# A change to a kernel

A Trainium2 kernel in Tile. Each change is traced through the code before it is run; then its result is given, and at the end why.

## The inputs

From the reference program:

~~~python
D_MODEL = 2048
BATCH = 1
SEQ = 256
DEPTH = 1
N_MIXERS = 4
MEM_LEN = 256
RMS_EPS = 1e-6
NEG = -1e30
BIG = 1e30
SSD_EXPAND = 2
SSD_D_INNER = SSD_EXPAND * D_MODEL
SSD_HEAD_DIM = 64
SSD_N_HEADS = SSD_D_INNER // SSD_HEAD_DIM
SSD_N_GROUPS = 8
SSD_HPG = SSD_N_HEADS // SSD_N_GROUPS
SSD_D_STATE = 128
SSD_CONV = 4
SSD_CHUNK = 128
SSD_CONV_DIM = SSD_D_INNER + 2 * SSD_N_GROUPS * SSD_D_STATE
SSD_IN_DIM = SSD_D_INNER + SSD_CONV_DIM + SSD_N_HEADS
NSA_HEAD_DIM = 128
NSA_N_HEADS = D_MODEL // NSA_HEAD_DIM
NSA_KV_GROUPS = 4
NSA_HPG = NSA_N_HEADS // NSA_KV_GROUPS
NSA_KV_DIM = NSA_KV_GROUPS * NSA_HEAD_DIM
NSA_CMP_BLOCK = 32
NSA_CMP_STRIDE = 16
NSA_CMP_HIDDEN = 256
NSA_SLC_BLOCK = 64
NSA_TOPK = 16
NSA_N_LOCAL = 2
NSA_WINDOW = 512
NSA_Q_BLOCK = 64
NSA_WIN_Q_BLOCK = 128
NSA_IN_DIM = NSA_N_HEADS * NSA_HEAD_DIM + 6 * NSA_KV_DIM + 3 * NSA_N_HEADS
SGU_CHUNK = 128
SGU_WIDTH = 2 * D_MODEL
SGU_GROUPS = 8
SGU_GROUP_DIM = SGU_WIDTH // SGU_GROUPS
XA_HEADS = 4
def setup_inputs(seed=0):
    out = dict(first_inputs(seed))
    for name, value in second_inputs(seed + 1).items():
        if name != "x":
            out[name + "_2"] = value
    return out
def setup_inputs(seed=0):
    import zlib
    import numpy as np
    out = dict(_drawn_inputs(seed))
    spreads = {}
    factors = {'ffn_conv_b': 3.42,
     'kv_norm_g_2': 8.0,
     'fgate_b_2': 64.0,
     'norm1_g_2': 5.354,
     'norm2_g_2': 8.0,
     'conv_b_2': 8.0,
     'final_g_2': 7.958}
    for name, (base, spread) in spreads.items():
        noise = np.random.default_rng([zlib.crc32(name.encode()), seed]).standard_normal(out[name].shape)
        drawn = base * np.exp(spread * noise) if base else spread * noise
        out[name] = __import__('jax').numpy.asarray(drawn.astype(out[name].dtype))
    for name, factor in factors.items():
        out[name] = (out[name] * factor).astype(out[name].dtype)
    return out
~~~

## The kernel

This version passes the check below. Parts that the changes do not touch are left out, as marked.

~~~python
import math
from contextlib import ExitStack
import concourse.bass as bass
import concourse.tile as tile
from concourse import mybir
from concourse._compat import with_exitstack
F32 = mybir.dt.float32
F32R = mybir.dt.float32r
I32 = mybir.dt.int32
AF = mybir.ActivationFunctionType
ALU = mybir.AluOpType
AX = mybir.AxisListType
PSUM = bass.MemoryType.PSUM
P = 128
T = 256
D = 2048
KD = D // P
SLAB = 1024
BPS = SLAB // P
KCM = 8
EPS = 1e-6
NEG = -1e30
SSD_INNER = 4096
SSD_G = 8
SSD_H = 64
SSD_DIN = SSD_INNER + 2 * 1024
FFN_H = 5632
NF = FFN_H // P
N_BUCKETS = 32
MAX_DISTANCE = 128
def _cols(c0, n=P):
    return [(c0, n, 0)]
def outer(kt, n):
    return [(k, j) for k in range(kt) for j in range(n)]
def staggered(ks, n, tail=4):
    head, last = ks[: len(ks) - tail], ks[len(ks) - tail :]
    return [(k, j) for k in head for j in range(n)] + [(k, j) for j in range(n) for k in last]
OUT = (range(0, 5), range(5, 11), range(11, 16))
MIX_ORDER = [8, 9, 10, 11] + list(range(8)) + [12, 13, 14, 15]
def make_plan():
    plan = []
    def add(name, src, chunks, order):
        plan.append((name, src, chunks, order))
    def add_out(pre, src, ks, tail):
        for i, r in enumerate(OUT):
            add(f"{pre}{i}", src, [_cols(c * P) for c in r], staggered(ks, len(r), tail))
    B0, C0, X0 = SSD_INNER + 4096, SSD_INNER + 5120, SSD_INNER
    dt_cols = [(SSD_INNER + SSD_DIN, SSD_H, 0)]
    add("s0", "ssd_w_in", [dt_cols, _cols(B0), _cols(C0), _cols(X0)], outer(KD, 4))
    for g in range(SSD_G):
        for j in range(0 if g else 1, 4):
            add(f"xs{g}_{j}", "ssd_w_in", [_cols(X0 + (4 * g + j) * P)], outer(KD, 1))
        if g:
            add(f"B{g}", "ssd_w_in", [_cols(B0 + g * P)], outer(KD, 1))
            add(f"C{g}", "ssd_w_in", [_cols(C0 + g * P)], outer(KD, 1))
        for j in range(4):
            add(f"z{g}_{j}", "ssd_w_in", [_cols((4 * g + j) * P)], outer(KD, 1))
    add_out("so", "ssd_w_out", list(range(32)), 4)
    add("xk", "xa_w_kv", [_cols(h * P) for h in range(4)], outer(KD, 4))
    add("xq", "xa_w_q", [_cols(h * P) for h in range(4)], outer(KD, 4))
    for i, r in enumerate(((0, 1), (2, 3))):
        add(f"xv{i}", "xa_w_kv", [_cols(512 + c * P) for c in r], outer(KD, 2))
    add_out("xo", "xa_w_o", list(range(4)), 0)
    def ffn(pre, up, down):
        add(f"{pre}up0", up, [_cols(0), _cols(FFN_H), _cols(P), _cols(FFN_H + P)], outer(KD, 4))
        for c in range(2, NF):
            add(f"{pre}g{c}", up, [_cols(c * P)], outer(KD, 1))
            add(f"{pre}v{c}", up, [_cols(FFN_H + c * P)], outer(KD, 1))
        add_out(f"{pre}dn", down, list(range(NF)), 4)
    ffn("f", "ffn_w_up", "ffn_w_down")
    aq, akv, aiq = 0, 1024, 1280
    aik = 2304
    aiw, bq, bk, bv, bf = aik + 64, aik + 80, aik + 80 + 1024, aik + 80 + 2048, aik + 80 + 3072
    misc = [(aik, 64, 0), (aiw, 16, 64), (bf, 8, 96)]
    add("kv", "w_in_2", [_cols(akv), _cols(akv + P), misc, _cols(bk)], outer(KD, 4))
    for c in range(2):
        add(f"bv{c}", "w_in_2", [_cols(bv + (4 * c + j) * P) for j in range(4)], outer(KD, 4))
    for c in range(8):
        add(f"iq{c}", "w_in_2", [_cols(aiq + c * P)], outer(KD, 1))
    for h in range(8):
        add(f"uk{h}", "w_uk", [_cols(h * P)], outer(2, 1))
    for c in range(2):
        add(f"uv{c}", "w_uv", [_cols((4 * c + j) * P) for j in range(4)], outer(2, 4))
    for i in MIX_ORDER:
        if i >= 8:
            if i > 8:
                add(f"bk{i - 8}", "w_in_2", [_cols(bk + (i - 8) * P)], outer(KD, 1))
            add(f"bq{i - 8}", "w_in_2", [_cols(bq + (i - 8) * P)], outer(KD, 1))
        else:
            add(f"aq{i}", "w_in_2", [_cols(aq + i * P)], outer(KD, 1))
    add_out("wo", "w_o_2", MIX_ORDER, 4)
    ffn("s", "w_up_2", "w_down_2")
    return plan
PLAN = make_plan()
NBLK = sum(len(g[3]) for g in PLAN)
NSLAB = -(-NBLK // BPS)
PCOLS = {}
_n = 0
for _name, _w in (
    [(k, KD) for k in ("gpre0", "gpre1", "gpre2", "gpost0", "gpost1", "gpost2", "gmem",
                       "n1", "n2", "fin")]
    + [("scw", 4 * 48), ("scb", 48), ("sD", 32), ("sng", 32),
       ("fcw", 3 * 88), ("fcb", 88), ("gcw", 3 * 88), ("gcb", 88), ("kvg", 2), ("fgb", 8)]
):
    PCOLS[_name] = (_n, _w)
    _n += _w
NPAR = _n
@with_exitstack
def net(ctx: ExitStack, tc: tile.TileContext, A: dict, out: bass.AP, out_tm: bass.AP):
    nc = tc.nc
    V, S, G, TE = nc.vector, nc.scalar, nc.gpsimd, nc.tensor
    per = ctx.enter_context(tc.tile_pool(name="per", bufs=1, side="left"))
    dram = ctx.enter_context(tc.tile_pool(name="dram", bufs=1, space=bass.MemoryType.DRAM))
    top = ctx.enter_context(tc.tile_pool(name="top", bufs=1, side="right"))
    top.tile([P, 8], F32, tag="top", name="top")
    psum = ctx.enter_context(tc.tile_pool(name="psum", bufs=1, space=PSUM))
    banks = {}
    def psum_banks(acc):
        banks.update(acc=list(range(acc)), sm=list(range(acc, 8)))
    def bank(kind):
        b = banks[kind].pop(0)
        banks[kind].append(b)
        return psum.tile([P, 512], F32, tag=f"b{b}", name=kind, bufs=1)
    def acc_ps():
        return bank("acc")
    def sm_ps():
        return bank("sm")
    psum_banks(5)
    cst = per.tile([P, 4, P], F32, tag="cst", name="cst")
    par = per.tile([P, NPAR], F32, tag="par", name="par")
    ident, upper, later, causal = (cst[:, i, :] for i in range(4))
    ones = per.tile([P, P], F32, tag="ones", name="ones")
    def pc(name, i, rows=slice(0, P)):
        c0, w = PCOLS[name]
        assert i < w
        return par[rows, c0 + i : c0 + i + 1]
    raws, slabs = [], []
    LOADS, splits = 4, [4]
    ahead = {}
    pos = [0]
    gi = [0]
    def next_block(n=1):
        b = pos[0]
        pos[0] += n
        s, o = divmod(b, BPS)
        assert o + n <= BPS
        while len(raws) <= min(s + LOADS, NSLAB - 1):
            i = len(raws)
            raws.append(per.tile([P, SLAB], F32, tag="raw", name=f"raw{i}", bufs=5))
            if i in ahead:
                ahead[i]()
            step = SLAB // 2 if i == 0 else SLAB
            for c in range(0, SLAB, step):
                nc.sync.dma_start(raws[i][:, c : c + step], A["w"][i][:, c : c + step])
        while len(slabs) <= min(s + splits[0], NSLAB - 1):
            i = len(slabs)
            sp = per.tile([P, 2, SLAB], F32R, tag="split", name=f"sp{i}", bufs=5)
            step = SLAB // 2 if i == 0 else SLAB
            for c in range(0, SLAB, step):
                sl = slice(c, c + step)
                S.activation(sp[:, 0, sl], raws[i][:, sl], AF.Copy)
                V.tensor_tensor(sp[:, 1, sl], raws[i][:, sl], sp[:, 0, sl], op=ALU.subtract)
            slabs.append(sp)
            if i == 0:
                per.tile([P, 8], F32, tag="pad", name="pad")
        sp = slabs[s]
        return sp[:, 0, o * P : (o + n) * P], sp[:, 1, o * P : (o + n) * P]
    waiting = []
    def after(n, fn):
        waiting.append((pos[0] + n, fn))
    def due():
        while any(w[0] <= pos[0] for w in waiting):
            waiting.pop(min(range(len(waiting)), key=lambda i: waiting[i][0]))[1]()
    def take(name):
        g = PLAN[gi[0]]
        assert g[0] == name, (g[0], name)
        gi[0] += 1
        return len(g[2]), g[3]
    def proj(name, act, evac, mid=None, each=None, wide=True, early=0, delay=0):
        n, order = take(name)
        ps, left = {}, {}
        for k, j in order:
            left[j] = left.get(j, 0) + 1
        last = {j: left[j] for j in left}
        done, seen = [], set()
        rows = list(dict.fromkeys(k for k, _ in order))
        for k, j in order:
            i = rows.index(k)
            for r in rows[i : i + 1 + early] if early else ():
                act(r)
            hi, lo = next_block()
            a = act(k)
            if each is not None and k not in seen:
                each(k)
            seen.add(k)
            if j not in ps:
                ps[j] = acc_ps()
            first = left[j] == last[j]
            left[j] -= 1
            if wide:
                TE.matmul(ps[j], hi, a.rearrange("p a t -> p (a t)"), start=first, stop=False)
            else:
                for c in range(2):
                    TE.matmul(ps[j][:, :T], hi, a[:, c], start=first and c == 0, stop=False)
            TE.matmul(ps[j][:, :T], lo, a[:, 0], start=False, stop=left[j] == 0)
            due()
            if left[j] == 0:
                if mid is None:
                    evac(j, ps[j])
                else:
                    done.append(j)
        if mid is not None:
            finish = mid()
            def rest():
                finish()
                for j in done:
                    evac(j, ps[j])
            if delay:
                after(delay, rest)
            else:
                rest()
    def total(ps, rows=None, dst=None):
        b = per.tile([P, T], F32, tag="tb", name="tb", bufs=3)
        S.activation(b, ps[:, T:], AF.Copy)
        if dst is None:
            dst = per.tile([P, T], F32, tag="ts", name="ts", bufs=3)
        V.tensor_tensor(dst, ps[:, :T], b, op=ALU.add)
        if rows is not None:
            V.tensor_tensor(dst, dst, rows, op=ALU.mult)
        return dst
    def times(ps, rows):
        dst = per.tile([P, T], F32, tag="ts", name="ts", bufs=3)
        V.tensor_tensor(dst, ps[:, :T], rows, op=ALU.mult)
        return dst
    def proj_tm(name, act, evac):
        n, order = take(name)
        kt = order[-1][0] + 1
        ps = [acc_ps(), acc_ps()]
        for k in range(kt):
            hi, lo = next_block(n)
            a = act(k)
            for t in range(2):
                sl = slice(t * P, (t + 1) * P)
                TE.matmul(ps[t][:, : n * P], a[:, 0, sl], hi, start=k == 0, stop=False)
                TE.matmul(ps[t][:, : n * P], a[:, 0, sl], lo, start=False, stop=False)
                TE.matmul(ps[t][:, : n * P], a[:, 1, sl], hi, start=False, stop=k == kt - 1)
            due()
        for t in range(2):
            evac(t, ps[t][:, : n * P])
    def keep_warm(n, lhs, rhs):
        p = sm_ps()
        for _ in range(n):
            TE.matmul(p[:, : rhs.shape[-1]], lhs, rhs, start=True, stop=True)
    def row(name, bufs=3):
        return per.tile([P, T], F32, tag="row", name=name, bufs=bufs)
    def rstd_ps(sq, dim, eps, name, warm=(0, 0)):
        ps = sm_ps()
        for i, q in enumerate(sq):
            for t in range(2):
                TE.matmul(ps[:, t : t + 1], q[:, t * P : (t + 1) * P], ones[:, 0:1],
                          start=i == 0 and t == 0, stop=i == len(sq) - 1 and t == 1)
        if warm[0]:
            keep_warm(warm[0], ones, sq[-1][:, :P])
        def c2(n):
            return per.tile([P, 2], F32, tag=n, name=f"{name}_{n}", bufs=2)
        v, hv, y, t = c2("r_v"), c2("r_hv"), c2("r_y"), c2("r_t")
        V.tensor_scalar(v, ps[:, 0:2], 1.0 / dim, eps, op0=ALU.mult, op1=ALU.add)
        V.tensor_scalar(y.bitcast(I32), v.bitcast(I32), -0.5, float(0x5F3759DF),
                        op0=ALU.mult, op1=ALU.add)
        V.tensor_scalar(hv, v, -0.5, None, op0=ALU.mult)
        for _ in range(3):
            for i in range(2):
                c = slice(i, i + 1)
                V.scalar_tensor_tensor(t[:, c], y[:, c], hv[:, c], y[:, c],
                                       op0=ALU.mult, op1=ALU.mult)
            V.scalar_tensor_tensor(y, t, 1.5, y, op0=ALU.add, op1=ALU.mult)
        p2 = sm_ps()
        for i in range(2):
            TE.transpose(p2[:, i * P : (i + 1) * P], y[:, i : i + 1].broadcast_to([P, P]), ident)
        if warm[1]:
            keep_warm(warm[1], y[:, 0:1].broadcast_to([P, P]), ones)
        return y, p2[:, :T]
    def rstd(sq, dim, eps, name):
        y, ps = rstd_ps(sq, dim, eps, name)
        return y, to_row(ps, name)
    def to_row(ps, name):
        r = row(f"{name}_row")
        S.activation(r, ps, AF.Copy)
        return r
    def split(dst, src, gain=None):
        if gain is None:
            S.activation(dst[:, 0], src, AF.Copy)
            V.tensor_tensor(dst[:, 1], src, dst[:, 0], op=ALU.subtract)
        else:
            S.activation(dst[:, 0], src, AF.Copy, scale=gain)
            V.scalar_tensor_tensor(dst[:, 1], src, gain, dst[:, 0], op0=ALU.mult, op1=ALU.subtract)
    def htile(name):
        return per.tile([P, 2, T], F32R, tag="h", name=name, bufs=16)
    def fly(name):
        return per.tile([P, 2, T], F32R, tag="fly", name=name, bufs=6)
    class Squares:
        def __init__(self, name, n, alone=2):
            self.n, self.alone, self.i = n, alone, 0
            self.acc = [per.tile([P, T], F32, tag="sqa", name=f"{name}{c}", bufs=3)
                        for c in range(2)]
            self.tiles = list(self.acc) if n > 2 else []
        def add(self, src):
            i = self.i
            self.i += 1
            if i < 2 and self.n > 2:
                S.activation(self.acc[i], src, AF.Square)
                return
            q = per.tile([P, T], F32, tag="sq", name="sq", bufs=3)
            S.activation(q, src, AF.Square)
            if i >= self.n - self.alone:
                self.tiles.append(q)
            else:
                a = self.acc[i % 2]
                V.tensor_tensor(a, a, q, op=ALU.add)
        def rstd(self, *args):
            return rstd(self.sums(), *args)
        def sums(self):
            assert self.i == self.n
            return self.tiles
    def parts(tiles):
        return lambda k: tiles[k]
    def onfly(src, gain=None):
        have = {}
        def act(k):
            if k not in have:
                have[k] = fly(f"fly{k}")
                split(have[k], src(k), None if gain is None else gain(k))
            return have[k]
        return act
    yg_stack, ssd_stack = ExitStack(), ExitStack()
    sp = ssd_stack.enter_context(
        tc.tile_pool(name="ssd", bufs=1, side="left", reuse_waits="tile"))
    dta = sp.tile([P, 2, SSD_H], F32, tag="dta", name="dta")
    xin_stack = ExitStack()
    xin = xin_stack.enter_context(tc.tile_pool(name="xin", bufs=1, side="right"))
    x0 = [xin.tile([P, 2, T], F32, tag=f"x{i}", name=f"x{i}") for i in range(8)]
    assert PCOLS["gpre0"][0] == 0
    nc.sync.dma_start(par[:, :KD], A["par"][:, :KD])
    for i in range(8):
        ahead[i] = lambda i=i: nc.sync.dma_start(x0[i], A["x"][:, 2 * i : 2 * i + 2, :])
    V.memset(ones, 1.0)
    keep_warm(12, ones, ones)
    warm = per.tile([P, 1], F32, tag="warm", name="warm")
    S.activation(warm, ones[:, :1], AF.Tanh)
    ahead[8] = lambda: nc.sync.dma_start(cst, A["cst"])
    ahead[9] = lambda: nc.sync.dma_start(par[:, KD:], A["par"][:, KD:])
    ahead[10] = lambda: nc.sync.dma_start(dta, A["dta"])
    xh, st, s0 = [], {}, {}
    def x_part(k):
        if k == len(xh):
            xh.append(htile(f"xh{k}"))
            split(xh[k], x0[k // 2][:, k % 2, :], pc("gpre0", k))
        return xh[k]
    def x_norm():
        s = Squares("x0", KD)
        for k in range(KD):
            s.add(x0[k // 2][:, k % 2, :])
        def finish():
            st["col"], st["row"] = s.rstd(D, EPS, "x0")
        return finish
    proj("s0", x_part, lambda j, ps: s0.update({j: ps}), mid=x_norm, wide=False)
    xin_stack.close()
    c0, _ = PCOLS["scw"]
    half = per.tile([P, 32], F32, tag="half", name="half")
    V.memset(half, 0.5)
    G.tensor_tensor(par[:, c0 : c0 + 240], par[:, c0 : c0 + 240], half[:, :1].broadcast_to([P, 240]),
                    op=ALU.mult)
    def conv4_silu(dst, ps, c, narrow=True):
        u = (times if narrow else total)(ps, xrow)
        a = sp.tile([P, T], F32, tag="cv", name="cv", bufs=3)
        S.activation(a, u, AF.Identity, scale=pc("scw", 3 * 48 + c), bias=pc("scb", c))
        for sh in (1, 2, 3):
            V.scalar_tensor_tensor(a[:, sh:], u[:, : T - sh], pc("scw", (3 - sh) * 48 + c),
                                   a[:, sh:], op0=ALU.mult, op1=ALU.add)
        th = sp.tile([P, T], F32, tag="th", name="th", bufs=2)
        S.activation(th, a, AF.Tanh)
        V.scalar_tensor_tensor(dst, th, 1.0, a, op0=ALU.add, op1=ALU.mult)
    def z_gate(dst, ps):
        u = total(ps, xrow)
        th = sp.tile([P, T], F32, tag="th", name="thz", bufs=2)
        S.activation(th, u, AF.Tanh, scale=0.5)
        V.scalar_tensor_tensor(dst, th, 1.0, u, op0=ALU.add, op1=ALU.mult)
    def softplus(dst, x, tmp, sign):
        ab, e, r, s2, q = tmp
        V.tensor_scalar(ab, x, -1.0, None, op0=ALU.mult)
        V.tensor_tensor(ab, ab, x, op=ALU.min)
        S.activation(e, ab, AF.Exp)
        V.tensor_scalar(r, e, 2.0, None, op0=ALU.add)
        V.reciprocal(r, r)
        V.tensor_tensor(r, r, e, op=ALU.mult)
        V.tensor_tensor(s2, r, r, op=ALU.mult)
        V.tensor_scalar(q, s2, 2.0 / 17, None, op0=ALU.mult)
        for n in (15, 13, 11, 9, 7, 5, 3):
            V.scalar_tensor_tensor(q, q, 2.0 / n, s2, op0=ALU.add, op1=ALU.mult)
        V.scalar_tensor_tensor(q, q, 2.0, r, op0=ALU.add, op1=ALU.mult)
        V.tensor_scalar(ab, x, sign, 0.0, op0=ALU.mult, op1=ALU.max)
        V.tensor_tensor(dst, ab, q, op=ALU.add)
    dtm = sp.tile([P, 2, SSD_H], F32, tag="dtm", name="dtm")
    acs = sp.tile([P, 2, SSD_H], F32, tag="acs", name="acs")
    dte = sp.tile([P, SSD_H], F32, tag="dte", name="dte")
    csd = dram.tile([SSD_H, T], F32, name="csd")
    def steps(raw):
        n = SSD_H
        w = sp.tile([P, 8, 2, n], F32, tag="R", name="w", bufs=3)
        y = w[:, 5]
        p = sm_ps()
        for c in range(2):
            TE.transpose(p[:, c * n : (c + 1) * n], raw[:, c * P : (c + 1) * P], ident[:n, :n])
        for c in range(2):
            V.scalar_tensor_tensor(y[:, c], p[:, c * n : (c + 1) * n], st["col"][:, c : c + 1],
                                   dta[:, 0], op0=ALU.mult, op1=ALU.add)
        softplus(dtm, y, [w[:, c] for c in range(5)], 1.0)
        S.activation(dta[:, 1], dta[:, 1], AF.Exp)
        atm = sp.tile([P, 2, n], F32, tag="atm", name="atm")
        V.scalar_tensor_tensor(atm, dtm, -1.0, dta[:, 1].unsqueeze(1).broadcast_to([P, 2, n]),
                               op0=ALU.mult, op1=ALU.mult)
        return atm
    def decays(atm):
        n = SSD_H
        cs = sp.tile([n, T], F32, tag="R", name="cs", bufs=3)
        p = sm_ps()
        for c in range(2):
            TE.matmul(p[:n, c * P : (c + 1) * P], atm[:, c, :], upper, start=True, stop=True)
        V.tensor_copy(cs, p[:n, :T])
        nc.sync.dma_start(csd, cs)
        p = sm_ps()
        for c in range(2):
            TE.matmul(p[:, c * n : (c + 1) * n], upper, atm[:, c, :], start=True, stop=True)
        TE.matmul(p[:, 2 * n : 3 * n], later, atm[:, 0, :], start=True, stop=True)
        V.tensor_copy(acs.rearrange("p c h -> p (c h)"), p[:, : 2 * n])
        S.activation(dte, p[:, 2 * n : 3 * n], AF.Exp)
    def group_tiles(g):
        return (sp.tile([P, T], F32, tag="Bm", name=f"Bm{g}", bufs=2),
                sp.tile([P, T], F32, tag="Cm", name=f"Cm{g}", bufs=2),
                sp.tile([P, 4, T], F32, tag="xs", name=f"xs{g}", bufs=2))
    xrow = sp.tile([P, T], F32, tag="xrow", name="xrow")
    V.tensor_copy(xrow, st["row"])
    tiles0 = Bm, Cm, xs = group_tiles(0)
    dt_raw = sp.tile([SSD_H, T], F32, tag="dtr", name="dtr")
    S.activation(dt_raw, s0[0][:SSD_H, :T], AF.Copy)
    conv4_silu(Bm, s0[1], 32)
    conv4_silu(Cm, s0[2], 40)
    conv4_silu(xs[:, 0, :], s0[3], 0)
    atm = steps(dt_raw)
    for j in range(1, 4):
        proj(f"xs0_{j}", parts(xh), lambda _, ps: conv4_silu(xs[:, j, :], ps, j), wide=False)
    splits[0] = 1
    ygp = yg_stack.enter_context(
        tc.tile_pool(name="ygp", bufs=1, side="right", reuse_waits="tile"))
    yg = [ygp.tile([P, 4, T], F32, tag=f"yg{g}", name=f"yg{g}") for g in range(SSD_G)]
    ysq = Squares("ysq", 32)
    def scored(Bm, Cm):
        p = sm_ps()
        TE.matmul(p[:, :T], Bm[:, :P], Cm, start=True, stop=True)
        TE.matmul(p[:, T : 3 * P], Bm[:, P:], Cm[:, P:], start=True, stop=True)
        return p
    def scores_in(p):
        cb = sp.tile([P, 3, P], F32, tag="cb", name="cb", bufs=2)
        S.activation(cb[:, 1, :], p[:, P:T], AF.Copy)
        for c in (0, 2):
            V.tensor_tensor(cb[:, c, :], p[:, c * P : (c + 1) * P], upper, op=ALU.mult)
        return cb
    def masks(g, cb, M):
        def rows(c):
            m = sp.tile([P, 8, P], F32, tag="R", name=f"R{g}_{c}", bufs=3)
            src = csd[8 * g : 8 * g + 8, c * P : (c + 1) * P]
            nc.sync.dma_start(m, bass.AP(tensor=src.tensor, offset=src.offset,
                                         ap=[[0, P], [T, 8], [1, P]]))
            return m
        def within(c, m):
            for h in range(8):
                V.tensor_scalar(m[:, h, :], m[:, h, :], acs[:, c, 8 * g + h : 8 * g + h + 1], 0.0,
                                op0=ALU.subtract, op1=ALU.min)
            S.activation(m, m, AF.Exp)
            V.tensor_tensor(m, m, cb[:, 2 * c, :].unsqueeze(1).broadcast_to([P, 8, P]),
                            op=ALU.mult)
            return m
        def between():
            m = rows(1)
            e = sp.tile([P, 8, P], F32, tag="R", name=f"E{g}", bufs=3)
            S.activation(e, m, AF.Exp)
            V.tensor_tensor(e, e, cb[:, 1, :].unsqueeze(1).broadcast_to([P, 8, P]), op=ALU.mult)
            M.append(e)
            after(16, lambda: M.append(within(1, m)))
        M.append(within(0, rows(0)))
        after(16, between)
    def turned_xs(xs):
        ps = []
        for c in range(2):
            p = sm_ps()
            for j in range(4):
                TE.transpose(p[:, j * P : (j + 1) * P], xs[:, j, c * P : (c + 1) * P], ident)
            ps.append(p)
        return ps
    def steps_in(g, ps):
        xdt = []
        for c, p in enumerate(ps):
            xd = sp.tile([P, 8, 64], F32, tag="xdt", name="xdt", bufs=3)
# ... lines 504 to 507 left out
        xde = sp.tile([P, 8, 64], F32, tag="xde", name="xde", bufs=1)
# ... lines 509 to 525 left out
    def gated(g, xs, ps):
        for i, p in enumerate(ps):
            for j in (2 * i, 2 * i + 1):
                t = sp.tile([P, T], F32, tag="cv", name="yx", bufs=3)
                V.scalar_tensor_tensor(t, xs[:, j, :], pc("sD", 4 * g + j),
                                       p[:, (j % 2) * T : (j % 2 + 1) * T],
                                       op0=ALU.mult, op1=ALU.add)
                V.tensor_tensor(yg[g][:, j, :], t, yg[g][:, j, :], op=ALU.mult)
                ysq.add(yg[g][:, j, :])
    held = []
    def cluster(g, Bm, Cm, xs):
        back = held.pop() if held else None
        ps = results(*back) if back else None
        sc = scored(Bm, Cm)
        tx = turned_xs(xs)
        if back:
            gated(back[0], back[1], ps)
        xd = steps_in(g, tx)
        cb, M = scores_in(sc), []
        held.append((g, xs, M, xd))
        after(14, lambda: masks(g, cb, M))
    def last():
        g, xs, M, xd = held.pop()
        gated(g, xs, results(g, xs, M, xd))
# ... lines 550 to 570 left out
    xp = ctx.enter_context(tc.tile_pool(name="xp", bufs=1, side="left", reuse_waits="tile"))
    X = [xp.tile([P, 4, T], F32, tag=f"X{i}", name=f"X{i}") for i in range(4)]
    def m4tile(name):
        return xp.tile([P, 4, T], F32, tag="m", name=name, bufs=4)
    def of4(tiles, k):
        return tiles[k // 4][:, k % 4, :]
# ... lines 577 to 581 left out
    _, yrow = ysq.rstd(SSD_INNER, 4 * EPS, "yn")
    mh, mst = [], {}
    msq = Squares("msq", KD, 0)
    def memory(k):
        h = htile(f"mh{k}")
        split(h, of4(memr, k), pc("gmem", k))
        mh.append(h)
        msq.add(of4(memr, k))
        if k == KD - 1:
            mst["col"], mst["row"] = msq.rstd(D, EPS, "mem")
# ... lines 592 to 594 left out
        def gain():
            while gained:
                dst, t, g = gained.pop(0)
                S.activation(dst, t, AF.Copy, scale=g)
        for i, r in enumerate(OUT):
            def ev(j, ps):
                k = r[j]
                if k // 4 not in m:
                    m[k // 4] = m4tile(f"{pre}m{k}")
                t = total(ps, rows) if wide else ps[:, :T]
                s.add(t)
                gained.append((of4(m, k), t, pc(gpost, k)))
                if i < 2:
                    gain()
# ... lines 609 to 614 left out
                def each(k):
                    t, left = divmod(k - 8, 3) if i == 0 else divmod(k - 2, 3)
                    if left == 0 and 0 <= t < (8 if i == 0 else KD - 8):
                        side(t + (0 if i == 0 else 8))
            proj(f"{pre}{i}", act(), ev, each=each, wide=wide, early=2)
        return m, s, gain
    def residual(m, s, gain, gpre, name, tile_of, warm=(0, 0)):
        _, r_ps = rstd_ps(s.sums(), D, EPS, name + "r", warm)
        gain()
        hs, r_sb = [], []
        def upto(k):
            while len(hs) <= k:
                a = len(hs)
                b = a + (1 if a < 2 else 2)
                x, mm = (t[a // 4][:, a % 4 : a % 4 + b - a, :] for t in (X, m))
# ... lines 630 to 634 left out
                for i in range(a, b):
                    h = tile_of(f"{name}{i}")
                    split(h, of4(X, i), pc(gpre, i))
                    hs.append(h)
            return hs[k]
        return upto
    def x_stats(name, st):
        def mid():
            s = Squares(f"{name}sq", KD, 0)
            for k in range(KD):
                s.add(of4(X, k))
            def finish():
                st["col"], st["row"] = s.rstd(D, EPS, name)
            return finish
        return mid
# ... lines 650 to 653 left out
    ap = xa_stack.enter_context(
        tc.tile_pool(name="xa", bufs=1, side="right", reuse_waits="tile"))
    hs = residual(m, osq, gain, "gpre1", "ha",
                  lambda n: ap.tile([P, 2, T], F32R, tag="ha", name=n, bufs=16))
# ... lines 658 to 665 left out
    def scores(h):
# ... lines 667 to 670 left out
        mx = ap.tile([P, 2], F32, tag="mx", name="mx", bufs=2)
        V.tensor_reduce(out=mx, in_=p.rearrange("p (t m) -> p t m", t=2), axis=AX.X, op=ALU.max)
        V.tensor_scalar(mx, mx, -scale, None, op0=ALU.mult)
        e = ap.tile([P, 2, T], F32, tag="e", name="e", bufs=2)
        sm = ap.tile([P, 2], F32, tag="smm", name="smm", bufs=2)
# ... lines 676 to 682 left out
    def transposed(h, e):
        p = sm_ps()
        for mt in range(2):
            for t in range(2):
                TE.transpose(p[:, mt * T + t * P : mt * T + (t + 1) * P],
                             e[:, t, mt * P : (mt + 1) * P], ident)
        pt = ap.tile([P, 2, T], F32, tag="pt", name="pt", bufs=4)
        S.activation(pt.rearrange("p a b -> p (a b)"), p, AF.Copy)
        pts[h] = pt
    def ev(j, ps):
        qx[j] = total(ps, st["row"], ap.tile([P, T], F32, tag="q", name=f"q{j}", bufs=4))
        after(4 + 8 * j, lambda: scores(j))
    proj("xq", hs, ev, mid=x_stats("xa", st), early=2, delay=8)
    def attended(heads):
        ps = {}
        for h in heads:
            ps[h] = sm_ps()
            for mt in range(2):
                TE.matmul(ps[h][:, :T], vt[:, mt, h * P : (h + 1) * P], pts[h][:, mt, :],
                          start=mt == 0, stop=mt == 1)
        for h in heads:
            oh[h] = fly(f"xo{h}")
            split(oh[h], ps[h][:, :T])
    for i in range(2):
        proj_tm(f"xv{i}", parts(mh),
                lambda t, ps: S.activation(vt[:, t, i * T : (i + 1) * T], ps, AF.Copy,
                                           scale=mst["col"][:, t : t + 1]))
# ... lines 710 to 712 left out
    def ffn(pre, hs, cw, cb, side=None):
        stack = ExitStack()
        hp = stack.enter_context(
            tc.tile_pool(name=pre + "hp", bufs=1, side="right", reuse_waits="tile"))
        hid = {}
        st = {}
        gate = {}
        def conv3(ps, c):
            u = total(ps, st["row"])
            a = hp.tile([P, T], F32, tag="a", name="a", bufs=3)
            S.activation(a, u, AF.Identity, scale=pc(cw, 2 * 88 + c), bias=pc(cb, c))
            for sh in (1, 2):
                V.scalar_tensor_tensor(a[:, sh:], u[:, : T - sh], pc(cw, (2 - sh) * 88 + c),
                                       a[:, sh:], op0=ALU.mult, op1=ALU.add)
            return a
        def ev_gate(c, ps):
            a = conv3(ps, c)
            gate[c] = hp.tile([P, T], F32, tag="gt", name="gt", bufs=2)
            S.activation(gate[c], a, AF.Silu)
        def ev_val(c, ps):
            a = conv3(ps, NF + c)
            hid[c] = hp.tile([P, T], F32, tag=f"hid{c}", name=f"hid{c}")
            V.tensor_tensor(hid[c], gate[c], a, op=ALU.mult)
        proj(f"{pre}up0", hs, lambda j, ps: (ev_val if j % 2 else ev_gate)(j // 2, ps),
             mid=x_stats(pre, st), early=2, delay=8)
        if side is not None:
            side()
        for c in range(2, NF):
            proj(f"{pre}g{c}", hs, lambda _, ps: ev_gate(c, ps))
            proj(f"{pre}v{c}", hs, lambda _, ps: ev_val(c, ps))
        return stack, hid
    bd2 = dram.tile([8, P, 384], F32, name="bd2")
    def position_bias():
        t5 = fly("t5").bitcast(F32).rearrange("p a t -> p (a t)")
        G.dma_start(t5[:N_BUCKETS, :392], A["t5"])
        p = sm_ps()
        TE.matmul(p[:8, :384], t5[:N_BUCKETS, 384:392], t5[:N_BUCKETS, :384], start=True, stop=True)
        bvec = fly("bvec").bitcast(F32).rearrange("p a t -> p (a t)")[:8, :384]
        S.activation(bvec, p[:8, :384], AF.Copy)
        bd = dram.tile([8, 384], F32, name="bd")
        G.dma_start(bd, bvec)
        G.dma_start(bd2, bass.AP(tensor=bd.tensor, offset=bd[0:1].offset,
                                 ap=[[384, 8], [0, P], [1, 384]]))
# ... lines 756 to 762 left out
    mp = mx_stack.enter_context(
        tc.tile_pool(name="mix", bufs=1, side="right", reuse_waits="tile"))
    st = {}
    cm = mp.tile([P, 384], F32, tag="cm", name="cm")
# ... lines 767 to 769 left out
    HALF = ((0, P), (P, 384))
    cd = dram.tile([8, T], F32, name="cd")
    cum = mp.tile([P, 2, 8], F32, tag="cum", name="cum")
    kidx = mp.tile([P, T], F32, tag="kidx", name="kidx")
    wtm = mp.tile([P, 2, P], F32, tag="wtm", name="wtm")
    sel = mp.tile([P, 384], F32, tag="sel", name="sel")
    V.tensor_copy(sel, cm)
    def idx_scores(i, ps):
        q = total(ps, st["row"])
        def scores():
            for hh in range(2):
                h = 2 * i + hh
                r = slice(hh * 64, hh * 64 + 64)
                p = sm_ps()
                TE.matmul(p[:, :P], q[r, :P], kidx[r, :P], start=True, stop=True)
                TE.matmul(p[:, P:384], q[r, P:], kidx[r, :], start=True, stop=True)
                rl = mp.tile([P, 384], F32, tag="rl", name="rl", bufs=2)
                S.activation(rl, p[:, :384], AF.Relu, scale=0.125)
                for t, (a, b) in enumerate(HALF):
                    V.scalar_tensor_tensor(sel[:, a:b], rl[:, a:b], wtm[:, t, 64 + h : 65 + h],
                                           sel[:, a:b], op0=ALU.mult, op1=ALU.add)
        after(8, scores)
    craw, ckv, kbs = {}, {}, {}
    def latents(j, ps):
        if j < 2:
            craw[j] = total(ps, st["row"],
                            mp.tile([P, 384], F32, tag="lg", name="craw", bufs=2)[:, :T])
        else:
# ... lines 798 to 801 left out
            for k in range(2):
                V.scalar_tensor_tensor(craw[k], craw[k], pc("kvg", k), crow,
                                       op0=ALU.mult, op1=ALU.mult)
                ckv[k] = fly(f"ckv{k}")
                split(ckv[k], craw[k])
    def misc(ms):
        V.tensor_copy(kidx[:64], ms[:64])
# ... lines 809 to 814 left out
        y = mp.tile([P, 2, 8], F32, tag="fy", name="fy")
        c0, _ = PCOLS["fgb"]
        V.tensor_tensor(y, wtm[:, :, 96:104],
                        par[:, c0 : c0 + 8].unsqueeze(1).broadcast_to([P, 2, 8]), op=ALU.add)
        lf = mp.tile([P, 2, 8], F32, tag="lf", name="lf")
        tmp = mp.tile([P, 5, 2, 8], F32, tag="lgt", name="lgt")
        softplus(lf, y, [tmp[:, c] for c in range(5)], -1.0)
        V.tensor_scalar(lf, lf, -1.0, None, op0=ALU.mult)
        def sums():
# ... lines 824 to 832 left out
            cums = mp.tile([8, T], F32, tag="rl", name="cums", bufs=2)
# ... lines 834 to 836 left out
    def ev(j, ps):
        if j < 2:
            latents(j, ps)
        elif j == 2:
            craw[2] = total(ps, st["row"], mp.tile([P, T], F32, tag="rl", name="ms", bufs=2))
        else:
            kbs[0] = total(ps, st["row"], mp.tile([P, T], F32, tag="kb", name="kb", bufs=2))
            misc(craw[2])
            latents(2, None)
    proj("kv", hs, ev, mid=x_stats("mx", st), early=2, delay=8)
    tbias = []
    for i in range(4):
        tbias.append(per.tile([P, 2, T], F32, tag="fly", name=f"tbias{i}", bufs=6))
# ... lines 850 to 852 left out
    vb = mp.tile([P, 2, 1024], F32, tag="vb", name="vb")
    for c in range(2):
        proj_tm(f"bv{c}", hs,
                lambda t, ps: S.activation(vb[:, t, c * 512 : (c + 1) * 512], ps, AF.Copy,
                                           scale=st["col"][:, t : t + 1]))
    for c in range(8):
        proj(f"iq{c}", hs, lambda _, ps: idx_scores(c, ps))
    m8 = mp.tile([P, 2, 8], F32, tag="m8", name="m8")
    def select():
        for t, (a, b) in enumerate(HALF):
            V.max(out=m8[:, t, :], in_=sel[:, a:b])
            V.match_replace(out=sel[:, a:b], in_to_replace=m8[:, t, :], in_values=sel[:, a:b],
                            imm_value=-3e38)
    def selected():
        V.tensor_scalar(sel, sel, -2e38, NEG, op0=ALU.is_gt, op1=ALU.mult)
        V.tensor_tensor(sel, sel, cm, op=ALU.add)
# ... lines 869 to 871 left out
    ka = mp.tile([P, 8, T], F32, tag="ka", name="ka")
    va = mp.tile([P, 2, 1024], F32, tag="va", name="va")
    for h in range(8):
        proj(f"uk{h}", parts(ckv), lambda _, ps: total(ps, None, ka[:, h, :]))
    for c in range(2):
        proj_tm(f"uv{c}", parts(ckv),
                lambda t, ps: S.activation(va[:, t, c * 512 : (c + 1) * 512], ps, AF.Copy))
    mix = {}
    def attend(i, ps, k, v, bias, op):
        q = total(ps, st["row"])
        after(6, lambda: cluster((i, q, k, v, bias, op)))
    weighed, turned_w = [], []
    def cluster(head=None):
# ... lines 885 to 899 left out
        if w is not None:
            pt = mp.tile([P, 384], F32, tag="ptx", name="ptx", bufs=2)
# ... lines 902 to 907 left out
        if head is not None:
            l = mp.tile([P, 384], F32, tag="lg", name="lg", bufs=2)
            V.scalar_tensor_tensor(l, ps[:, :384], scale, bias, op0=ALU.mult, op1=op)
            mx = mp.tile([P, 2], F32, tag="mxx", name="mxx", bufs=2)
            sm = mp.tile([P, 2], F32, tag="smx", name="smx", bufs=2)
# ... lines 913 to 925 left out
    for i in MIX_ORDER:
        h = i % 8
        vs = slice(h * P, (h + 1) * P)
        bias = mp.tile([P, 384], F32, tag="bias", name="bias", bufs=3)
        if i >= 8:
            cb = mp.tile([P, T], F32, tag="cumb", name="cumb", bufs=2)
# ... lines 932 to 936 left out
            if h:
                kb = mp.tile([P, T], F32, tag="kb", name="kb", bufs=2)
# ... lines 939 to 951 left out
    for i, r in enumerate(OUT):
        def ev(j, ps):
            k = r[j]
            V.tensor_tensor(of4(X, k), of4(X, k), total(ps), op=ALU.add)
            h = htile(f"h2_{k}")
            split(h, of4(X, k), pc("n2", k))
            hs.append(h)
        if i == 1:
# ... lines 960 to 965 left out
    def scaled():
        for k in unscaled:
            if k // 4 not in o:
                o[k // 4] = m4tile(f"o{k // 4}")
            S.activation(of4(o, k), of4(X, k), AF.Copy, scale=pc("fin", k))
        unscaled.clear()
    for i, r in enumerate(OUT):
        def ev(j, ps):
            k = r[j]
            V.tensor_tensor(of4(X, k), of4(X, k), total(ps), op=ALU.add)
            s.add(of4(X, k))
            unscaled.append(k)
            if i < 2:
                scaled()
# ... lines 980 to 997 left out
    fstack.close()
    assert gi[0] == len(PLAN)
def _pack_weights(np, src):
    w = np.zeros((NSLAB, P, SLAB), np.float32)
    b = 0
    for _, name, chunks, order in PLAN:
        m = src[name]
        for k, j in order:
            s, o = divmod(b, BPS)
            for c0, n, d0 in chunks[j]:
                w[s, :, o * P + d0 : o * P + d0 + n] = m[k * P : (k + 1) * P, c0 : c0 + n]
            b += 1
    return w
def _cm(np, v):
    v = np.asarray(v)
    return v.reshape(-1, v.shape[-1] // P, P).transpose(2, 0, 1).reshape(P, -1)
def _bucket(np):
    n = np.arange(256)
    exact = N_BUCKETS // 2
    nf = np.maximum(n, 1).astype(np.float32)
    large = exact + (np.log(nf / exact) / math.log(MAX_DISTANCE / exact)
                     * (N_BUCKETS - exact)).astype(np.int32)
    return np.where(n < exact, n, np.minimum(large, N_BUCKETS - 1))
# ... lines 1021 to 1055 left out
    def tok(a):
        return np.ascontiguousarray(a[0].T.reshape(KD, P, T).transpose(1, 0, 2))
# ... lines 1058 to 1066 left out
def _result(np, r):
    o = np.asarray(r["out"]).transpose(1, 0, 2).reshape(KCM * P, T).T
    return np.concatenate([o, np.asarray(r["out_tm"]).reshape(T, -1)], 1)
def kernel(**inputs):
# ... lines 1071 to 1075 left out
    aps = {
        k: nc.dram_tensor(k, v.shape, mybir.dt.from_np(v.dtype), kind="ExternalInput").ap()
        for k, v in arrays.items()
    }
    out = nc.dram_tensor("out", (P, KCM, T), F32, kind="ExternalOutput").ap()
    out_tm = nc.dram_tensor("out_tm", (2, P, D - KCM * P), F32, kind="ExternalOutput").ap()
# ... lines 1082 to 1086 left out
~~~

## The check

Each version is built for the chip and then run in the instruction-level simulator with its race detector on. The run must end, and the outputs must be finite and agree with the reference within bounds. A version can fail by a data race, a semaphore race, a deadlock, NaN or inf, wrong values, a read of memory that it has not written, or a refusal by the build. The simulator fills memory that was never written with NaN and refuses most reads of bytes that still belong to an earlier tile. Tile gives a tile its slot at its first write; tiles of one tag take their slots in the order in which the code first writes them, while other ready work may be reordered; a deadlock over slots is found when the kernel is built.

## Change 1, to the kernel above

~~~diff
--- before.py
+++ after.py
@@ -92,6 +92,7 @@
     ffn("s", "w_up_2", "w_down_2")
     return plan
 PLAN = make_plan()
+TOKEN_MAJOR = ("xv", "bv", "uv", "sdn")
 NBLK = sum(len(g[3]) for g in PLAN)
 NSLAB = -(-NBLK // BPS)
 PCOLS = {}
@@ -135,6 +136,9 @@
         assert i < w
         return par[rows, c0 + i : c0 + i + 1]
     raws, slabs = [], []
+    mine = [g[0].startswith(TOKEN_MAJOR) for g in PLAN for _ in g[3]]
+    moving = [2 * sum(mine[i : i + BPS]) > len(mine[i : i + BPS])
+              for i in range(0, len(mine), BPS)]
     LOADS, splits = 4, [4]
     ahead = {}
     pos = [0]
@@ -154,7 +158,9 @@
                 nc.sync.dma_start(raws[i][:, c : c + step], A["w"][i][:, c : c + step])
         while len(slabs) <= min(s + splits[0], NSLAB - 1):
             i = len(slabs)
-            sp = per.tile([P, 2, SLAB], F32R, tag="split", name=f"sp{i}", bufs=5)
+            off = 8 if moving[i] else 0
+            sp = per.tile([P, 2 * SLAB + 16], F32R, tag="split", name=f"sp{i}", bufs=5)
+            sp = sp[:, off : off + 2 * SLAB].rearrange("p (a n) -> p a n", a=2)
             step = SLAB // 2 if i == 0 else SLAB
             for c in range(0, SLAB, step):
                 sl = slice(c, c + step)
@@ -262,7 +268,7 @@
         if warm[0]:
             keep_warm(warm[0], ones, sq[-1][:, :P])
         def c2(n):
-            return per.tile([P, 2], F32, tag=n, name=f"{name}_{n}", bufs=2)
+            return per.tile([P, 2], F32, tag=n, name=f"{name}_{n}", bufs=1)
         v, hv, y, t = c2("r_v"), c2("r_hv"), c2("r_y"), c2("r_t")
         V.tensor_scalar(v, ps[:, 0:2], 1.0 / dim, eps, op0=ALU.mult, op1=ALU.add)
         V.tensor_scalar(y.bitcast(I32), v.bitcast(I32), -0.5, float(0x5F3759DF),
~~~

### Trace

1. Hunks in order.
   - `TOKEN_MAJOR` is a new tuple of group-name prefixes.
   - `mine` and `moving` are Python lists over `PLAN`, one flag per block and then one per slab.
   - Each slab of tag `split` becomes `[P, 2 * SLAB + 16]`, viewed at column 0 or 8 as `[P, 2, SLAB]`, with `bufs=5` kept.
   - The helper `c2` drops tags `r_v`, `r_hv`, `r_y` and `r_t` from two slots to one.

2. Are the list lengths right? `mine` has one entry per block, so NBLK in all. Stepping by BPS = 8 gives ceil(NBLK/8) entries, which is NSLAB. The index `i` stops at `NSLAB - 1`. A short last slab is compared with its own length. The slice bound closes this.

3. Is the slab view in bounds? The tile has 2064 columns. With `off` = 8 the view covers 8..2055; with 0 it covers 0..2047. The rearrange gives hi at 0..1023 and lo at 1024..2047 of the view. The S and V writes fill both halves (slab 0 in two steps of 512), and `next_block` returns slices of that same view. The 16 spare columns are never read. The 32-byte shift is a multiple of the 4-byte element, which is the start-alignment rule on the Trainium skill's SBUF page. The dtype stays F32R for both writer and matmul.

4. Space: five slabs grow by 64 bytes each, 320 bytes per partition, and the four small tags give some back. The total cannot be formed, since several pools' lines are left out; the growth is small.

5. Now the single slots. `v`, `hv` and `t` live only inside one `rstd_ps` call. `y` does not: `return y, p2[:, :T]` hands it out, and callers keep it as `col`. A later `y` of tag `r_y` can take the slot only after the last reader of the earlier one.

6. First trip: x0's `y` is kept in `st["col"]` and read in `steps`, by `scalar_tensor_tensor` with `st["col"][:, c : c + 1]`. The next printed rstd is "yn", after all SSD groups. `steps` needs dt_raw, dta, `ident` and this column, none of which depends on "yn", so it can finish first. That hand-over closes.

7. Next trip: "yn" discards its column. Its `y` is released after its own iterations and transposes, so "mem" can take the slot.

8. Middle trip: `memory` at k = 15 sets `mst["col"]` from the "mem" rstd. Its printed late reader is the `xv{i}` evacuation, `scale=mst["col"][:, t : t + 1]`, for i = 0 and 1. Before that code comes `hs = residual(m, osq, gain, "gpre1", "ha", ...)`, which calls `rstd_ps(s.sums(), D, EPS, name + "r", warm)` and writes a new `r_y`. With two slots, "yn" and "mem" hold one each and "har" takes the one "yn" left. With one slot, "har" must wait for the xv1 evacuation.

9. Can xv run early, since its activations `mh` do not depend on "har"? Group "xq" precedes xv in `PLAN`: 16 rows × 4 chunks = 64 blocks, 8 slabs' worth. The tags `raw` and `split` hold five slabs each and are first written in code order. The slabs with xv1's last blocks therefore need early xq slabs released by xq's matmuls. Those read `hs(k)`, tiles made by `upto`. Part of `upto` is left out, but residual obtains `r_ps` from the "har" rstd for this update, and `r_ps` is the transpose of "har"'s `y`. Reordering ready work does not help, because the slabs themselves are exhausted.

10. The cycle: "har" `y` waits for xv1's read of the mem column; xv1 waits for its weight slab; that slab waits for xq's matmuls; these wait for `hs`; `hs` waits for "har" `y`. Could a left-out line copy the mem column into its own tile first? The printed assignment stores `y` itself and the printed reader names `mst["col"]`; no printed line copies it.

11. With two slots, does "xa" meet the same block? Its `y` needs mem's slot, but xq's matmuls no longer depend on that. `total` reads both halves of each PSUM bank before multiplying by `rows`, so the banks drain and xv can proceed. This separates the old count from the new one.

12. Other held columns: the mx column is read by bv0 and bv1, with the latents' normalisation possibly between (left out). The bv matmuls need `hs`, slabs and PSUM banks, so reordering may carry that one.

13. Ranking: the offset slab views close at the tile width and the writer slices. The single `r_y` slot gives a wait cycle between "mem", "har", xq and xv1 that holds on any order respecting the tags. The forecast is a deadlock over slots found at the build; the remaining doubt is a hidden copy of the column.

Verdict before the run: it deadlocks (chance of passing: 13 in 100).

### Result

The version deadlocked.

~~~text
DeadlockException: Deadlock detected!
Tile har_r_y_7567 (needed by I-7570, InstTensorScalarPtr from kernel.py::274) is waiting for a slot of tag 'r_y' of pool 'per' (bufs=1); all of that tag's slots are held by mem_r_y_6756.
Tile xkt_7589 (needed by I-7819, InstTensorTensor from kernel.py::233) is waiting for a slot of tag 'm' of pool 'xp' (bufs=4); all of that tag's slots are held by som0_6166, som12_7492, som4_6241, som8_6937.
Tile tb_7835 (needed by I-7836, InstActivation from kernel.py::230) is waiting for a slot of tag 'tb' (without tag= or offset=, a tile's tag is its name) of pool 'per' (bufs=3); all of that tag's slots are held by tb_7817, tb_7823, tb_7829.
Tile sp239_7887 (needed by I-7888, InstActivation from kernel.py::167) is waiting for a slot of tag 'split' of pool 'per' (bufs=5); all of that tag's slots are held by sp234_7738, sp235_7767, sp236_7796, sp237_7841, sp238_7866.
Tile raw244_7977 (needed by I-7978, InstDMACopy from kernel.py::158) is waiting for a slot of tag 'raw' of pool 'per' (bufs=5); all of that tag's slots are held by raw239_7864, raw240_7885, raw241_7906, raw242_7927, raw243_7948.
If the tiles on a line above must be live at the same time, raise bufs= for their tag or give some of them another tag.
  line 1088, in kernel: with tile.TileContext(nc) as tc:
~~~

## Trying a fix

Steps 8 and 10 found it: `har_r_y_7567` waits for tag `r_y`, whose single slot `mem_r_y_6756` holds for xv1's evacuation, and `sp239_7887` and `raw244_7977` show the slabs behind it stuck. `r_y` needs its second slot back; `r_v`, `r_hv` and `r_t` stay inside one call.

~~~diff
--- before.py
+++ after.py
@@ -269,5 +269,5 @@
             keep_warm(warm[0], ones, sq[-1][:, :P])
         def c2(n):
-            return per.tile([P, 2], F32, tag=n, name=f"{name}_{n}", bufs=1)
+            return per.tile([P, 2], F32, tag=n, name=f"{name}_{n}", bufs=2 if n == "r_y" else 1)
         v, hv, y, t = c2("r_v"), c2("r_hv"), c2("r_y"), c2("r_t")
         V.tensor_scalar(v, ps[:, 0:2], 1.0 / dim, eps, op0=ALU.mult, op1=ALU.add)
~~~

With two slots "har" takes the one that "yn" left while "mem" keeps its column, as in the passing kernel, so xq can release its slabs. The single slots of `r_v`, `r_hv` and `r_t` only make each call wait for the previous call's own work. The risk is space: the slabs still add 320 bytes per partition, the restored slot adds a little more, and the total rests partly on left-out lines. Chance of passing: 86 in 100.

The patched version passed the check.

The run confirms the repair and settles the forecast's doubt about space: the build fits with the wider slabs and two `r_y` slots; the patched version was not run on a chip. The patch cures the fault for the check. It gives up the lower count of one of the four tags, and keeps the shifted slab views and single slots for `r_v`, `r_hv` and `r_t`, none of which was tested alone.

## Why change 1 failed

The deciding rule is that a tile waits while earlier tiles hold all slots of its tag, as the build's message shows, and a tile that a helper hands out holds its slot until its last access, here its last read, is done. Before the change, the second `r_y` slot protected these lines: "har" could take the one that "yn" had left, because `_, yrow = ysq.rstd(...)` discards that column, while the memory column stayed live for xv.

On a chip. The build stops while the instructions are being ordered, so no program exists and nothing reaches a chip.

The trace in hindsight. The forecast was right. Steps 8 to 10 decided it.

Step 11 is false: "Its `y` needs mem's slot". `residual` takes `_, r_ps`, so "har" discards its column and its `y` has no printed reader after its own call; with two slots "xa" can use that slot while "mem" stays live. The PSUM draining argument there was therefore unnecessary.

Step 9, and through it the last link of step 10, rested on the left-out part of `upto`. The result settles step 10's doubt about a hidden copy of the column: "mem" still held the slot. Step 12 rested on left-out lines; the failing run stops earlier and does not settle that place at one slot (not run). The patched version keeps two `r_y` slots.

To carry over. When a change lowers `bufs` for a tag whose tile a helper returns, follow each caller that keeps the tile to its last reader, and check whether a later tile of that tag must be written before work in front of that reader, including weight slabs taken in code order, can finish.
